# Rework of the schedule and buffers around the delta-rule solve and inverse, the modulation rows, the attention bias tiles and the hand-over to the attention loop

A Trainium2 kernel in Tile, reviewed for correctness before it was run.

## The reference

~~~python
import math
import jax, jax.numpy as jnp
from jax import lax
import numpy as np
D_MODEL = 1024
BATCH = 1
SEQ = 1024
DEPTH = 1
CHUNK = 64
A_HEADS = 8
A_DK = 128
A_DV = 128
A_CONV = 4
A_W = A_HEADS * A_DV
B_HEADS = 16
B_DH = 64
B_W = B_HEADS * B_DH
B_PREV_CHUNKS = 8
B_MAX_REL = 256
B_REL_SIZE = CHUNK - 1 + B_MAX_REL + 1
D_FF = 2816
FFN_CONV = 3
N_BRANCHES = 2
IN_SPLITS = (3 * A_W, 4 * A_W, 4 * A_W + A_HEADS, 4 * A_W + 2 * A_HEADS,
             4 * A_W + 2 * A_HEADS + B_W, 4 * A_W + 2 * A_HEADS + 2 * B_W,
             4 * A_W + 2 * A_HEADS + 3 * B_W)
IN_COLS = 4 * A_W + 2 * A_HEADS + 3 * B_W + N_BRANCHES * D_MODEL
DEEPNORM_ALPHA = (2.0 * DEPTH) ** 0.25
DEEPNORM_BETA = (8.0 * DEPTH) ** -0.25
LN_EPS = 1e-5
RMS_EPS = 1e-6
L2_EPS = 1e-6
NEG_INF = -1e30
kernel_name = "hybrid_deltanet_bandattn_convffn_deepnorm_adaln"
def layernorm(x, g, b):
    xf = x.astype(jnp.float32)
    mu = jnp.mean(xf, axis=-1, keepdims=True)
    var = jnp.mean(jnp.square(xf - mu), axis=-1, keepdims=True)
    y = (xf - mu) * lax.rsqrt(var + LN_EPS) * g.astype(jnp.float32) + b.astype(jnp.float32)
    return y.astype(x.dtype)
def causal_dwconv(x, w):
    k_width, ch = w.shape
    return lax.conv_general_dilated(
        x, w[:, None, :].astype(x.dtype), window_strides=(1,), padding=[(k_width - 1, 0)],
        dimension_numbers=("NWC", "WIO", "NWC"), feature_group_count=ch)
def l2norm(x):
    return x * lax.rsqrt(jnp.sum(jnp.square(x), axis=-1, keepdims=True) + L2_EPS)
def chunk_gated_delta_rule(q, k, v, g, beta):
    b_, s_, h_, dk = q.shape
    dv = v.shape[-1]
    n_chunks = s_ // CHUNK
    def to_chunks(t):
        return t.reshape(b_, n_chunks, CHUNK, h_, -1).transpose(0, 1, 3, 2, 4)
    q, k, v = to_chunks(q), to_chunks(k), to_chunks(v)
    g = g.reshape(b_, n_chunks, CHUNK, h_).transpose(0, 1, 3, 2)
    beta = beta.reshape(b_, n_chunks, CHUNK, h_).transpose(0, 1, 3, 2)
    g = jnp.cumsum(g, axis=-1)
    causal = jnp.tril(jnp.ones((CHUNK, CHUNK), dtype=bool))
    strict = jnp.tril(jnp.ones((CHUNK, CHUNK), dtype=bool), k=-1)
    diff = g[..., :, None] - g[..., None, :]
    decay = jnp.where(causal, jnp.exp(jnp.where(causal, diff, 0.0)), 0.0)
    k_beta = k * beta[..., None]
    v_beta = v * beta[..., None]
    a_low = jnp.where(strict, jnp.einsum("bnhid,bnhjd->bnhij", k_beta, k) * decay, 0.0)
    eye = jnp.eye(CHUNK, dtype=jnp.float32)
    rhs = jnp.concatenate([v_beta, k_beta * jnp.exp(g)[..., None]], axis=-1)
    sol = lax.linalg.triangular_solve(a_low + eye, rhs, left_side=True, lower=True,
                                      unit_diagonal=True)
    u = sol[..., :dv]
    w = sol[..., dv:]
    qk = jnp.where(causal, jnp.einsum("bnhid,bnhjd->bnhij", q, k) * decay, 0.0)
    def step(state, inp):
        q_n, k_n, u_n, w_n, qk_n, g_n = inp
        v_new = u_n - jnp.einsum("bhck,bhkv->bhcv", w_n, state)
        o_n = (jnp.einsum("bhck,bhkv->bhcv", q_n * jnp.exp(g_n)[..., None], state)
               + jnp.einsum("bhij,bhjv->bhiv", qk_n, v_new))
        g_last = g_n[..., -1]
        k_dec = k_n * jnp.exp(g_last[..., None] - g_n)[..., None]
        state = state * jnp.exp(g_last)[..., None, None] + jnp.einsum("bhck,bhcv->bhkv", k_dec, v_new)
        return state, o_n
    xs = tuple(jnp.moveaxis(t, 1, 0) for t in (q, k, u, w, qk, g))
    state0 = jnp.zeros((b_, h_, dk, dv), jnp.float32)
    _, o = lax.scan(step, state0, xs)
    return o.transpose(1, 0, 3, 2, 4).reshape(b_, s_, h_, dv)
def gated_deltanet(qkv, z, beta_raw, a_raw, conv_w, a_log, dt_bias, norm_w):
    b_, s_, _ = qkv.shape
    qkv = jax.nn.silu(causal_dwconv(qkv, conv_w))
    q, k, v = jnp.split(qkv.astype(jnp.float32), 3, axis=-1)
    q = l2norm(q.reshape(b_, s_, A_HEADS, A_DK)) * (A_DK ** -0.5)
    k = l2norm(k.reshape(b_, s_, A_HEADS, A_DK))
    v = v.reshape(b_, s_, A_HEADS, A_DV)
    beta = jax.nn.sigmoid(beta_raw.astype(jnp.float32))
    g = -jnp.exp(a_log.astype(jnp.float32)) * jax.nn.softplus(
        a_raw.astype(jnp.float32) + dt_bias.astype(jnp.float32))
    o = chunk_gated_delta_rule(q, k, v, g, beta)
    o = o * lax.rsqrt(jnp.mean(jnp.square(o), axis=-1, keepdims=True) + RMS_EPS)
    o = o * norm_w.astype(jnp.float32) * jax.nn.silu(z.astype(jnp.float32).reshape(b_, s_, A_HEADS, A_DV))
    return o.reshape(b_, s_, A_W).astype(qkv.dtype)
def chunk_band_attention(q, k, v, rel_bias):
    b_, s_, h_, dh = q.shape
    n_chunks = s_ // CHUNK
    pad = B_PREV_CHUNKS * CHUNK
    band = (B_PREV_CHUNKS + 1) * CHUNK
    k_pad = jnp.pad(k, ((0, 0), (pad, 0), (0, 0), (0, 0)))
    v_pad = jnp.pad(v, ((0, 0), (pad, 0), (0, 0), (0, 0)))
    qi = np.arange(CHUNK)[:, None]
    kj = np.arange(band)[None, :]
    dist = pad + qi - kj
    idx = np.clip(dist, -(CHUNK - 1), B_MAX_REL) + (CHUNK - 1)
    bias = rel_bias.astype(jnp.float32)[:, idx]
    key_chunk = jnp.arange(band) // CHUNK
    scale = dh ** -0.5
    def one_chunk(n):
        q_n = lax.dynamic_slice_in_dim(q, n * CHUNK, CHUNK, axis=1)
        k_n = lax.dynamic_slice_in_dim(k_pad, n * CHUNK, band, axis=1)
        v_n = lax.dynamic_slice_in_dim(v_pad, n * CHUNK, band, axis=1)
        valid = (n - B_PREV_CHUNKS + key_chunk) >= 0
        s = jnp.einsum("bqhd,bkhd->bhqk", q_n, k_n).astype(jnp.float32) * scale + bias
        s = jnp.where(valid, s, NEG_INF)
        p = jax.nn.softmax(s, axis=-1).astype(v.dtype)
        return jnp.einsum("bhqk,bkhd->bqhd", p, v_n)
    out = lax.map(one_chunk, jnp.arange(n_chunks))
    return out.transpose(1, 0, 2, 3, 4).reshape(b_, s_, h_ * dh)
def setup_inputs(seed: int = 0) -> dict:
    key = jax.random.key(seed)
    ks = jax.random.split(key, 24)
    def nrm(k, shape, scale):
        return jax.random.normal(k, shape, jnp.float32) * scale
    L = DEPTH
    x = nrm(ks[0], (BATCH, SEQ, D_MODEL), 1.0)
    c = nrm(ks[1], (BATCH, D_MODEL), 1.0)
    w_ada = nrm(ks[2], (L, D_MODEL, 6 * D_MODEL), D_MODEL ** -0.5)
    b_ada = nrm(ks[3], (L, 6 * D_MODEL), 0.02)
    w_in = nrm(ks[4], (L, D_MODEL, IN_COLS), D_MODEL ** -0.5)
    b_gate = nrm(ks[5], (L, N_BRANCHES * D_MODEL), 0.1)
    conv_a = nrm(ks[6], (L, A_CONV, 3 * A_W), A_CONV ** -0.5)
    a_log = jnp.log(jax.random.uniform(ks[7], (L, A_HEADS), jnp.float32, minval=1.0, maxval=16.0))
    dt = jnp.exp(jax.random.uniform(ks[8], (L, A_HEADS), jnp.float32,
                                    minval=math.log(1e-3), maxval=math.log(1e-1)))
    dt_bias = dt + jnp.log(-jnp.expm1(-dt))
    norm_a = 1.0 + nrm(ks[9], (L, A_DV), 0.05)
    rel_bias = nrm(ks[10], (L, B_HEADS, B_REL_SIZE), 0.2)
    w_branch_a = nrm(ks[11], (L, A_W, D_MODEL), A_W ** -0.5)
    w_branch_b = nrm(ks[12], (L, B_W, D_MODEL), B_W ** -0.5)
    w_o = nrm(ks[13], (L, D_MODEL, D_MODEL), DEEPNORM_BETA * D_MODEL ** -0.5)
    ln1_g = 1.0 + nrm(ks[14], (L, D_MODEL), 0.05)
    ln1_b = nrm(ks[15], (L, D_MODEL), 0.02)
    w_up = nrm(ks[16], (L, D_MODEL, 2 * D_FF), D_MODEL ** -0.5)
    conv_ffn = nrm(ks[17], (L, FFN_CONV, 2 * D_FF), FFN_CONV ** -0.5)
    b_conv_ffn = nrm(ks[18], (L, 2 * D_FF), 0.02)
    w_down = nrm(ks[19], (L, D_FF, D_MODEL), DEEPNORM_BETA * D_FF ** -0.5)
    ln2_g = 1.0 + nrm(ks[20], (L, D_MODEL), 0.05)
    ln2_b = nrm(ks[21], (L, D_MODEL), 0.02)
    return {"x": x, "c": c, "w_ada": w_ada, "b_ada": b_ada, "w_in": w_in, "b_gate": b_gate,
            "conv_a": conv_a, "a_log": a_log, "dt_bias": dt_bias, "norm_a": norm_a,
            "rel_bias": rel_bias, "w_branch_a": w_branch_a, "w_branch_b": w_branch_b, "w_o": w_o,
            "ln1_g": ln1_g, "ln1_b": ln1_b, "w_up": w_up, "conv_ffn": conv_ffn,
            "b_conv_ffn": b_conv_ffn, "w_down": w_down, "ln2_g": ln2_g, "ln2_b": ln2_b}
def reference(x, c, w_ada, b_ada, w_in, b_gate, conv_a, a_log, dt_bias, norm_a, rel_bias,
              w_branch_a, w_branch_b, w_o, ln1_g, ln1_b, w_up, conv_ffn, b_conv_ffn, w_down,
              ln2_g, ln2_b):
    b_, s_, d_ = x.shape
    c_act = jax.nn.silu(c)
    for l in range(DEPTH):
        mod = (c_act @ w_ada[l] + b_ada[l])[:, None, :]
        shift_t, scale_t, gate_t, shift_f, scale_f, gate_f = jnp.split(mod, 6, axis=-1)
        h = x * (1.0 + scale_t) + shift_t
        proj = h @ w_in[l]
        qkv_a, z_a, beta_raw, a_raw, q_b, k_b, v_b, gates = jnp.split(proj, IN_SPLITS, axis=-1)
        o_a = gated_deltanet(qkv_a, z_a, beta_raw, a_raw, conv_a[l], a_log[l], dt_bias[l], norm_a[l])
        o_b = chunk_band_attention(q_b.reshape(b_, s_, B_HEADS, B_DH),
                                   k_b.reshape(b_, s_, B_HEADS, B_DH),
                                   v_b.reshape(b_, s_, B_HEADS, B_DH), rel_bias[l])
        gate_a, gate_b = jnp.split(jax.nn.sigmoid(gates + b_gate[l]), N_BRANCHES, axis=-1)
        merged = gate_a * (o_a @ w_branch_a[l]) + gate_b * (o_b @ w_branch_b[l])
        mix = merged @ w_o[l]
        x = layernorm(DEEPNORM_ALPHA * x + gate_t * mix, ln1_g[l], ln1_b[l])
        h = x * (1.0 + scale_f) + shift_f
        u = causal_dwconv(h @ w_up[l], conv_ffn[l]) + b_conv_ffn[l]
        u_gate, u_val = jnp.split(u, 2, axis=-1)
        ffn = (jax.nn.silu(u_gate) * u_val) @ w_down[l]
        x = layernorm(DEEPNORM_ALPHA * x + gate_f * ffn, ln2_g[l], ln2_b[l])
    return x
_drawn_inputs = setup_inputs
def setup_inputs(seed=0):
    import zlib
    import numpy as np
    out = dict(_drawn_inputs(seed))
    spreads = {}
    factors = {'b_ada': 3.365,
     'b_gate': 8.0,
     'norm_a': 6.548,
     'rel_bias': 8.0,
     'ln1_b': 2.762,
     'b_conv_ffn': 8.0,
     'ln2_b': 2.756}
    for name, (base, spread) in spreads.items():
        noise = np.random.default_rng([zlib.crc32(name.encode()), seed]).standard_normal(out[name].shape)
        drawn = base * np.exp(spread * noise) if base else spread * noise
        out[name] = __import__('jax').numpy.asarray(drawn.astype(out[name].dtype))
    for name, factor in factors.items():
        out[name] = (out[name] * factor).astype(out[name].dtype)
    return out
~~~

## The kernel before

This version passed the check below.

Parts that the change does not touch are left out, as marked.

~~~python
import math
from contextlib import ExitStack, contextmanager, nullcontext
import concourse.bass as bass
import concourse.tile as tile
from concourse import mybir
from concourse.masks import make_identity
from concourse._compat import with_exitstack
F32 = mybir.dt.float32
F32R = mybir.dt.float32r
AF = mybir.ActivationFunctionType
ALU = mybir.AluOpType
AX = mybir.AxisListType
PSUM = bass.MemoryType.PSUM
DRAM = bass.MemoryType.DRAM
P = 128
S = 1024
D = 1024
NK = 8
NT = 8
HA = 8
HB = 16
ALPHA = 2.0 ** 0.25
LN_EPS = 1e-5
RMS_EPS = 1e-6
L2_EPS = 1e-6
NEG = -1e30
PF = 0
PC = 2000
NB = {}
RB = 3
WB = 3
LAG0 = 2
PTR = 0
G0 = 3
HM = 3
GA = (3, 2, 2, 2, 2, 2, 1)
INV0, INV00, INVS, OUT0, OUTS, TAIL0 = 38,180,14,14,8,10
WA, WB0 = 9, 10
EP = (4,12)
OL = (1,3,5)
PO = ((1, 5, 2, 3, 7, 6, 4), (1, 5, 2, 3, 7, 6, 4))
ED = ((4,0),(5,0),(5,1),(6,0))
MS = 6
FILL = (120, 124, 100, 112, 125, 130, 140, 110)
SHARE = (0.17, 0.28, 0.33, 0.22)
TS = (0,1,2)
PL = (0,1,2,3)
XM = (0,2,4,6,7)
XP = (0,2)
_T, _E0, _E1 = ([f"{n}{i}" for i in range(m)] for n, m in (("T", 4), ("A", 7), ("B", 7)))
def _at(group, step_, n, first=0):
    return tuple((group, first + step_ * i) for i in range(n))
OB = (*_T, *_E0[0::2], *_E1[0:4], *_at("GO", 1024, 4))
MA = (_E1[5], _E1[6], _E0[1], _E0[3], _E0[5], "GT", "SA", "SB")
AT = {
# ... lines 56 to 61 left out
    "one": _at("C", 0, 1, 736),
    "tmp": tuple(_T), "dT": _at("G", 0, 1), "fa": _at("G", 0, 1, 1024), "dd": _at("G", 0, 1, 2048),
    "xt": _at("G", 0, 1, 3072), "zd": _at("G", 0, 1, 3584),
    "ft": _at("F", 256, 2), "pr": _at("F", 256, 2, 512), "gt": _at("GG", 512, 2),
    "vn": _at("V", 128, 3), "sn": _at("V", 128, 3, 384), "jk": _at("V", 0, 1, 768),
    **{n: (_E0[i], _E1[i]) for i, n in enumerate(("y0", "y1", "am", "at", "kd", "vs", "sz"))},
    "smss": _at("SM", 16, 2), "smtail": _at("SM", 4, 2, 32),
    **{"sm" + n: _at("SM", 8, 2, 40 + 16 * i)
       for i, n in enumerate(("egl", "kss", "rk", "bk", "bkk", "nbe", "eq", "so", "ro"))},
    "v": (*_T, _E1[5], _E1[6]), "qs": (_E0[0], _E0[1], "GT"), "kh": (_E0[2], _E0[3], "SB"),
    "kl": (_E0[4], _E0[5], "SA"), "ob": (_E0[6],), "ph": (_E1[0], _E1[2]), "pl": (_E1[1], _E1[3]),
    "phx": _at("X", 512, 2), "plx": _at("X", 512, 2, 256),
    "bt": _at("GA", 640, 2), "sb": _at("GA", 640, 4, 1280), "lq": (*_at("FA", 256, 3, 256), ("GA", 3840)),
    "ot": (("FA", 0),), "mx": _at("MX", 4, 8),
    "gb": _at("GB", 512, 2), "macc": _at("M", 0, 1),
    "st": _at("ST", 12, 2), "mv": _at("ST", 4, 4, 36), "gtb": (_E1[0],),
    "r": (_E1[3], ("GL", 0)), "x1": _at("GL", 1024, 2, 1024),
# ... lines 79 to 89 left out
    "gfb": ("B2",), "gb2": ("B0", "B1"), "gb1": ("SA", "B3"), "sq": ("A1", "A3"),
    "acc": _at("ACC", 1024, 8), "xr": _at("XR", 1024, 4),
}
RINGS = {"d": (0, 1, 2), "c": (3, 4), "m": (5, 6), "i": (7,), "px": (3,), "pm": (4,),
# ... lines 94 to 97 left out
class Pool:
    def __init__(self, pool, bufs):
        self.pool, self.bufs, self.count = pool, bufs, {}
    def tile(self, shape, dtype, *, tag, name, bufs=None):
# ... lines 102 to 104 left out
        return self.pool.tile(shape, dtype, tag=f"{tag}_{i % n}", name=name, bufs=1)
@contextmanager
def open_pool(tc, name, bufs=1, **kw):
    with tc.tile_pool(name=name, bufs=1, reuse_waits="tile", **kw) as p:
# ... lines 109 to 116 left out
):
    nc = tc.nc
    PE, DVE, ACT, POOL, SP = nc.tensor, nc.vector, nc.scalar, nc.gpsimd, nc.sync
    dbg = dbg or {}
    def pool(name, **kw):
        return open_pool(tc, name, **kw)
    def dump(key, src):
        if key in dbg:
            SP.dma_start(dbg[key], src)
# ... lines 126 to 143 left out
    def load_split(h, l, src, he, le, a=1, cuts=1):
        raw = W.tile([P, 1024], F32, tag="raw", bufs=RB, name=nm("raw"))
# ... lines 146 to 149 left out
        for i in range(cuts):
            N = slice(1024 // cuts * i, 1024 // cuts * (i + 1))
# ... lines 152 to 160 left out
    oa_d = scr.tile([NK, P, S], F32, tag="oa_d", name="oa_d")
    ob_d = scr.tile([NK, P, S], F32, tag="ob_d", name="ob_d")
    x1_d = scr.tile([NT, P, D], F32, tag="x1_d", name="x1_d")
    rel_d = scr.tile([HB, P, 768], F32, tag="rel_d", name="rel_d")
    mod_d = scr.tile([1, 4 * D], F32, tag="mod_d", name="mod_d")
    gcum_d = scr.tile([HA, S], F32, tag="gcum_d", name="gcum_d")
    qk_d = scr.tile([2, 2 * NK, P, S], F32, tag="qk_d", name="qk_d")
    gates_d = scr.tile([2 * NK, P, S], F32, tag="gates_d", name="gates_d")
    ident = cst.tile([P, P], F32, tag="ident", name="ident")
    make_identity(nc, ident)
    mhalf = cst.tile([P, 2 * NT], F32, tag="mhalf", name="mhalf")
    POOL.memset(mhalf, -0.5)
    ones = cst.tile([P, P], F32, tag="ones", name="ones")
    DVE.memset(ones, 1.0)
    VO = {"c": 0, "b_ada": 8, "b_gate": 56, "b_ffn": 72, "conv_a": 116, "norm": 212,
          "ln1g": 213, "ln1b": 221, "conv_f": 229}
    vt = cst.tile([P, 361], F32, tag="vt", name="vt")
    def col(key, i):
        return vt[:, VO[key] + i:VO[key] + i + 1]
    uid = [0]
# ... lines 181 to 183 left out
    W = ctx.enter_context(pool("W"))
    hpool = ctx.enter_context(pool("hT"))
    hh = hpool.tile([P, NK, S], F32R, tag="hh", name="hh")
    hl = hpool.tile([P, NK, S], F32R, tag="hl", name="hl")
    slots = ctx.enter_context(pool("slots"))
    banks = ctx.enter_context(tc.tile_pool(name="ps", bufs=1, reuse_waits="tile", space=PSUM))
    turn, groups = {}, {}
    def group(key, slot, n, dtype=F32):
        if slot in ("hh", "hl"):
            groups[key] = hpool.tile([P, n], dtype, tag=slot, name=nm(slot))
        else:
            groups[key] = place(slot, [P, n], dtype, slot)
    def place(at, shape, dtype, name):
        if isinstance(at, str):
            if at[0] == "W":
                i = int(at[1:])
                return W.pool.tile(shape, dtype, tag=f"{('raw', 'wh', 'wl')[i // 3]}_{i % 3}", name=nm(name), bufs=1)
            return slots.tile(shape, dtype, tag=at, name=nm(name))
# ... lines 202 to 206 left out
        return v
    def step(ring, seq):
        i = turn.get(ring, 0)
        turn[ring] = i + 1
        return seq[i % len(seq)]
    def ring(key, shape, dtype=F32):
        return place(step(key, AT[key]), shape, dtype, key)
    def pbank(name, ring_):
        b = step("ps_" + ring_, RINGS[ring_])
        return banks.tile([P, 512], F32, tag=f"b{b}", name=name, bufs=1)
    def mtile(name, tag="m"):
        return pbank(name, tag)
    def dhalf(name):
        return pbank(name, "d")
    def wblock(src, a, he=ACT, le=POOL, cuts=1):
        wh = W.tile([P, 1024], F32R, tag="wh", bufs=WB, name=nm("wh"))
        wl = W.tile([P, 1024], F32R, tag="wl", bufs=WB, name=nm("wl"))
# ... lines 224 to 248 left out
    csil = cst.tile([P, NK], F32, tag="csil", name="csil")
# ... lines 250 to 265 left out
    GC = 7 * D + 2 * HA
# ... lines 267 to 312 left out
    LEAD, LAG = 2, LAG0
# ... lines 314 to 327 left out
    for j in range(NK):
# ... lines 329 to 335 left out
        for n in range(2):
            N = slice(512 * n, 512 * n + 512)
# ... lines 338 to 364 left out
    for n in range(2):
        N = slice(512 * n, 512 * n + 512)
# ... lines 367 to 424 left out
    B = [slice(32 * i, 32 * i + 32) for i in range(4)]
# ... lines 426 to 431 left out
    def sm(name, n=NT):
        return ring("sm" + name, [P, n])
    def rsq(v, key, n=NT):
        r_ = sm("r" + key, n)
        POOL.tensor_tensor(r_, v, mhalf[:, 0:n], ALU.pow)
# ... lines 437 to 534 left out
    def blocks_out(h, c):
        am, mm = c["am"], c["mm"]
        fa_d = scr.tile([4, NT, 32, 32], F32, tag="fa_d", bufs=2, name=nm("fa_d"))
# ... lines 538 to 547 left out
    def scores(h, c, g):
        G = slice(4 * g, 4 * g + 4)
# ... lines 550 to 561 left out
    def values(h, c, g):
        pv = mbank("pv")
        for t in range(4):
            lane.transpose(pv[:, t, :], c["vT"][:, 4 * g + t, :], ident)
        for t in range(4):
            u = 4 * g + t
            ACT.activation(c["vs"][:, u, :], pv[:, t, :], AF.Copy, scale=c["bk"][:, u:u + 1])
    def feed(h, n_gates, mods):
        c = cs[h]
        decay(h, c)
        k, q = Conv(h, 1), Conv(h, 0)
# ... lines 573 to 584 left out
        c["vT"] = v.y
        mod = mod_rows(mods[0]) if mods else iter(())
        next(mod, None)
        yield from v.half(0)
        c["am"] = big("am")
        for g in range(2):
            gram(h, c, g)
            yield 4
        blocks_out(h, c)
        if h == 0:
            for key in ("kT", "qT"):
                dump(key, flat(c[key]))
        yield from v.half(1)
        if h == 0:
            dump("vT", flat(c["vT"]))
        c["at"] = big("at")
        for g in range(2):
            scores(h, c, g)
            yield 4
        c["sz"], szw = big("sz"), wblock(kview(w_in2, 3 * D + h * P, P), NK)
        if mods[1:]:
            run(mod)
            mod = mod_rows(mods[1])
            next(mod)
        for n in range(2):
            ps = dhalf(nm("pz"))
            yield from project(ps, szw, n)
            ACT.activation(flat(c["sz"])[:, 512 * n:512 * n + 512], ps, AF.Silu)
            if n == 0:
                for g in range(2):
                    queries(h, c, g)
                    yield 2
                eq = c["eq"] = sm("eq")
                DVE.tensor_scalar(eq, c["ss"][:, NT:], P * RMS_EPS, P * RMS_EPS * L2_EPS, ALU.mult, ALU.add)
                POOL.tensor_tensor(flat(c["qT"]), flat(c["qT"]), flat(c["gb"]), ALU.mult)
        c["vs"] = big("vs")
        for g in range(2):
            values(h, c, g)
            yield 2
        run(mod)
        for i in range(n_gates + 1):
            if i == (h == 1):
                with tc.high_priority(offset=PF):
                    stage_solve(h, c)
            if i < n_gates:
                yield from gate_block(next(gates))
    def stage_solve(h, c):
        fa = c["fa"]
        ft = ring("ft", [P, 8, 32])
        POOL.tensor_copy(ft, tt0)
        for i in range(1, 32):
            pr = ring("pr", [P, 8, 32])
            DVE.tensor_tensor(pr[:, :, 0:i + 1], ft[:, :, 0:i + 1],
                              fa[:, i:i + 1, 0:i + 1].to_broadcast([P, 8, i + 1]), ALU.mult)
            DVE.tensor_reduce(ft[:, :, i:i + 1], pr[:, :, 0:i + 1], AX.X, ALU.add, negate=True)
        fr = ring("pr", [P, 8, 32])
        DVE.transpose(fr.rearrange("p c j -> p (c j)"), ft.rearrange("p c j -> p (c j)"))
        for b in (1, 3, 0, 2):
            for q in range(4):
                dst = dd[B[b], :, 32 * b + 8 * q:32 * b + 8 * q + 8]
                s_ = fr[B[q], :, 8 * b:8 * b + 8].rearrange("p c t -> p t c")
                if q % 2:
                    ACT.copy(dst, s_)
                else:
                    DVE.tensor_copy(dst, s_)
        for b in (1, 3, 0, 2):
            DVE.transpose(dt_[B[b], :, B[b]], dd[B[b], :, B[b]])
    def stage_inverse(h, c):
        am = c["am"]
        B0, B1, B2, B3 = B
        lo_, hi_ = slice(0, 64), slice(64, P)
        def ibank(name, n):
            return mtile(nm(name), "i")[:, 0:NT * n].rearrange("p (t d) -> p t d", t=NT)
        px_ = ibank("pxt", 64)
        for u in range(NT):
            for i, j, o in ((B0, B1, slice(0, 32)), (B2, B3, slice(32, 64))):
                lane.matmul(px_[i, u, o], am[:, u, i], dt_[:, u, j], start=True, stop=True)
        ACT.activation(xt[B0, :, 0:32], px_[B0, :, 0:32], AF.Copy, scale=-1.0)
        ACT.activation(xt[B2, :, 32:64], px_[B2, :, 32:64], AF.Copy, scale=-1.0)
        for b in (B2, B3):
            POOL.tensor_copy(am[b, :, b], dt_[b, :, b])
        POOL.memset(am[B1, :, B0], 0.0)
        POOL.memset(am[B3, :, B2], 0.0)
        for b in (B0, B1):
            POOL.tensor_copy(am[b, :, b], dt_[b, :, b])
        yield
        py = ibank("py", 32)
        for u in range(NT):
            lane.matmul(py[B2, u, :], dd[:, u, B2], xt[:, u, 32:64], start=True, stop=True)
            lane.matmul(py[B0, u, :], dd[:, u, B0], xt[:, u, 0:32], start=True, stop=True)
            lane.matmul(py[B1, u, :], xt[:, u, 0:32], dd[:, u, B0], start=True, stop=True)
        DVE.tensor_copy(am[B2, :, B3], py[B2])
        DVE.tensor_copy(dd[B1, :, B0], py[B1])
        ACT.copy(am[B0, :, B1], py[B0])
        yield
        pz = ibank("pzz", 64)
        for u in range(NT):
            lane.matmul(pz[lo_, u], am[:, u, lo_], am[:, u, hi_], start=True, stop=True)
        ACT.activation(zd[lo_], pz[lo_], AF.Copy, scale=-1.0)
        POOL.memset(am[hi_, :, lo_], 0.0)
        yield
        pT = ibank("pT", 64)
        for u in range(NT):
            lane.matmul(pT[lo_, u], dd[:, u, lo_], zd[:, u], start=True, stop=True)
        DVE.tensor_copy(am[lo_, :, hi_], pT[lo_])
        yield
    def stage_chain(h, c):
        kT, qT, kd, vs, am, at = (c[k] for k in ("kT", "qT", "kd", "vs", "am", "at"))
        st_ = None
        so = c["so"] = sm("so")
        for t in range(NT):
            if t:
                pks = mtile(nm("pks"), "c")
                lane.matmul(pks[:, 0:P], kT[:, t, :], st_, start=True, stop=True)
                DVE.scalar_tensor_tensor(vs[:, t, :], pks[:, 0:P], c["nbe"][:, t:t + 1],
                                         vs[:, t, :], ALU.mult, ALU.add)
                yield
            pv = mtile(nm("pvn"), "c")
            lane.matmul(pv[:, 0:P], am[:, t, :], vs[:, t, :], start=True, stop=True)
            vn = ring("vn", [P, P])
            ACT.copy(vn, pv[:, 0:P])
            yield
            if t < NT - 1:
                pu = mtile(nm("pu"), "c")
                lane.matmul(pu[:, 0:P], kd[:, t, :], vn, start=True, stop=True)
                sn = ring("sn", [P, P])
                if t == 0:
                    DVE.tensor_copy(sn, pu[:, 0:P])
                else:
                    DVE.scalar_tensor_tensor(sn, st_, c["egl"][:, t:t + 1], pu[:, 0:P],
                                             ALU.mult, ALU.add)
            po = mtile(nm("po"), "c")
            lane.matmul(po[:, 0:P], at[:, t, :], vn, start=True, stop=(t == 0))
            if t:
                lane.matmul(po[:, 0:P], qT[:, t, :], st_, start=False, stop=True)
            ACT.copy(at[:, t, :], po[:, 0:P])
            sumsq(so[:, t:t + 1], po[:, 0:P], po[:, 0:P])
            st_ = sn
            yield
    def stage_out(h, c):
        at, sz, so = c["at"], c["sz"], c["so"]
        DVE.scalar_tensor_tensor(so, so, 1.0 / P, c["eq"], ALU.mult, ALU.add)
        ro = rsq(so, "o")
        for t in range(NT):
            DVE.tensor_scalar(at[:, t, :], at[:, t, :], ro[:, t:t + 1], None, ALU.mult)
        yield
        for g in range(2):
            pt_ = mbank("pt", "c")
            for t in range(4):
                lane.transpose(pt_[:, t, :], at[:, 4 * g + t, :], ident)
            szg = flat(sz)[:, 512 * g:512 * g + 512]
            DVE.scalar_tensor_tensor(szg, flat(pt_), col("norm", 0), szg,
                                     ALU.mult, ALU.mult)
            yield
        with tc.issue_after(SP.dma_start(oa_d[h], flat(sz)).ins):
            for b in (2 * h, 2 * h + 1):
                SP.dma_start(
                    rel_d[b][:, 0:767],
                    rel_bias[:, b, :].partition_broadcast(P).rearrange("p o s -> p (o s)"))
        if h == 0:
            dump("oa0", flat(sz))
    Q0 = 4 * D + 2 * HA
    def qk_out(i, N, ps, key):
        hi, lo = (ring(key, [P, N.stop - N.start]).bitcast(F32R) for _ in range(2))
        if i < NK:
            ACT.activation(hi, ps, AF.Copy, scale=0.125)
            DVE.scalar_tensor_tensor(lo, ps, 0.125, f(hi), ALU.mult, ALU.subtract)
        else:
            ACT.copy(hi, ps)
            DVE.tensor_tensor(lo, ps, f(hi), ALU.subtract)
        for u, t_ in enumerate((hi, lo)):
            SP.dma_start(qk_d[u][i][:, N], f(t_))
    def qk_block(i):
        return halves("pqk", Q0 + i * P, lambda n, N, ps: qk_out(i, N, ps, "gt"))
    def gate_block(j):
        if isinstance(j, tuple):
            return qk_block(j[0])
        def use(n, N, ps):
            gt_ = ring("gt", [P, 512])
            ACT.activation(gt_, ps, AF.Tanh, bias=hbg[:, j:j + 1], scale=0.5)
            SP.dma_start(gates_d[j][:, N], gt_)
        return halves("pgt", GC + j * P, use, pend.pop("g", None))
    def mod_rows(cb):
        C = slice(2 * D + 512 * cb, 2 * D + 512 * cb + 512)
        acc = ring("gt", [P, 512])
        for k0 in range(0, NK, 2):
            rv = W.tile([P, 2, 512], F32, tag="raw", bufs=RB, name=nm("raw"))
            SP.dma_start(rv, w_ada2[k0 * P:(k0 + 2) * P, C].rearrange("(k p) n -> p k n", p=P))
            for k in (k0, k0 + 1):
                if k == 0:
                    DVE.tensor_scalar(acc, rv[:, 0, :], csil[:, 0:1], None, ALU.mult)
                else:
                    DVE.scalar_tensor_tensor(acc, rv[:, k - k0, :], csil[:, k:k + 1], acc,
                                             ALU.mult, ALU.add)
        yield
        pr_ = mtile(nm("pmod"), "i")
        lane.matmul(pr_, ones, acc, start=True, stop=True)
        row = ring("gt", [P, 512])[0:1, :]
        SP.dma_start(row, b_ada[:, C])
        DVE.tensor_tensor(row, row, pr_[0:1, :], ALU.add)
        SP.dma_start(mod_d[:, 512 * cb:512 * cb + 512], row)
    cs = [{} for _ in range(HA)]
    gates = iter([*range(1, 2 * NK), *((i,) for i in EP)])
    def run(stream):
        for _ in stream:
            pass
    def wave(stream, offset):
        with tc.high_priority(offset=offset):
            return next(stream, "end") != "end"
    run(gate_block(0))
    run(feed(0, G0, ()))
    lane.pinned = True
    older = None
    for h in range(HA - 1):
        fill, done = feed(h + 1, GA[h], (h, HA - 1)[:1 + (h == HM)]), 0
        total = 4 * 48 + 48 * GA[h] + 32 + 4
        if older is None:
            waves = []
        else:
            waves = [(older, OUT0), (older, OUT0 + OUTS), (older, OUT0 + 2 * OUTS)]
        inv, chain = stage_inverse(h, cs[h]), stage_chain(h, cs[h])
        i0 = INV0 if h else INV00
        waves += [(inv, i0 + INVS * i) for i in range(4)]
        c0 = i0 + 4 * INVS
        gaps = [WB0 if i % 3 == 0 else WA for i in range(22)]
        pos = [sum(gaps[:i]) for i in range(23)]
        waves += [(chain, c0 + (total - TAIL0 - c0) * p / pos[-1]) for p in pos]
        for stream, at_ in waves:
            while done < at_:
                done += next(fill, total)
            wave(stream, PC)
        while wave(chain, PC):
            pass
        if older is not None:
            while wave(older, PC):
                pass
        run(fill)
        older = stage_out(h, cs[h])
    oah, oal = hh, hl
    oahk = [oah[:, k, :] for k in range(NK)]
    oalk = [oal[:, k, :] for k in range(NK)]
    vts, ma, keys_low = {}, {}, []
    class Head:
        def __init__(self, h):
            self.h, self.p, self.e = h, h // 2, h % 2
            self.qs, self.kh = ring("qs", [P, S], F32R), ring("kh", [P, S], F32R)
            if h < 3:
                keys_low.append(ring("kl", [P, S], F32R))
                POOL.memset(f(keys_low[h][64:P, :]), 0.0)
            self.kl = keys_low[h % 3]
            self.bt = None
        def queries(self, N, src):
            qs = self.qs
            ACT.activation(qs[0:64, N], src, AF.Copy, scale=0.125)
            DVE.scalar_tensor_tensor(qs[64:P, N], src, 0.125, f(qs[0:64, N]), ALU.mult, ALU.subtract)
        def keys(self, N, src, at):
            kh, kl = self.kh, self.kl
            ACT.copy(kh[at:at + 64, N], src)
            ACT.copy(kh[64 - at:P - at, N], src)
            DVE.tensor_tensor(kl[0:64, N], src, f(kh[at:at + 64, N]), ALU.subtract)
        def load(self):
            E = slice(64 * self.e, 64 * self.e + 64)
            q, k = self.p, NK + self.p
            for dst, u, i in ((self.qs[0:64], 0, q), (self.kh[0:64], 0, k), (self.qs[64:P], 1, q),
                              (self.kh[64:P], 0, k), (self.kl[0:64], 1, k)):
                SP.dma_start(f(dst), qk_d[u][i][E])
        def bias(self):
            bt = self.bt = ring("bt", [P, 640])
            src = rel_d[self.h].rearrange("r s -> (r s)")[127:127 + 767 * P].rearrange("(p s) -> p s", p=P)
            for c in (slice(384, 640), slice(0, 384)):
                SP.dma_start(bt[:, c], src[:, c])
            POOL.memset(bt[0:64, 576:640], NEG)
            POOL.memset(bt[64:128, 0:64], NEG)
    heads = {}
    def head(h):
        if h not in heads:
            heads[h] = Head(h)
        return heads[h]
    def first_pair(key):
        def load():
            return wblock(kview(w_in2, Q0 + (key == "k") * D, P), NK, cuts=2)
        def body(w):
            for n in range(2):
                N = slice(512 * n, 512 * n + 512)
                ps = pbank(nm("pqk"), "qkv")
                yield from project(ps, w, n)
                for e in range(2):
                    if key == "q":
                        head(e).queries(N, ps[64 * e:64 * e + 64, :])
                    else:
                        head(e).keys(N, ps[64 * e:64 * e + 64, :], 64 * e)
        return load, body, True, -1
    def late(i):
        def body(w):
            for n in range(2):
                ps = pbank(nm("pqk"), "qkv")
                yield from project(ps, w, n)
                for c in (0, 256):
                    qk_out(i, slice(512 * n + c, 512 * n + c + 256), ps[:, c:c + 256], "lq")
        return lambda: wblock(kview(w_in2, Q0 + i * P, P), NK, cuts=2), body, True, -1
    def v_proj(g):
        def load():
            return [wblock(w_in2[4 * P * i:4 * P * i + 4 * P,
                                 Q0 + 2 * D + 256 * g:Q0 + 2 * D + 256 * g + 256].rearrange(
                                     "(k p) n -> p k n", p=P), 4, cuts=2) for i in range(2)]
        def body(w):
            for t in range(NT):
                ps = pbank(nm("pv"), "qkv")
                for k in range(NK):
                    wh, wl = w[k // 4]
                    for r, a in ((hh, wh), (hh, wl), (hl, wh)):
                        lane.matmul(ps[:, 0:256], r[:, k, t * P:t * P + P], a[:, k % 4, :],
                                    start=(k == 0 and r is hh and a is wh),
                                    stop=(k == NK - 1 and r is hl))
                        yield 0.52
                if t == 0:
                    for q in range(2):
                        vts[2 * g + q] = [ring("v", [P, 4, 2, P], F32R) for _ in range(2)]
                for q in range(2):
                    dst = vts[2 * g + q][t // 4][:, t % 4]
                    src = ps[:, P * q:P * q + P].rearrange("p (e d) -> p e d", e=2)
                    ACT.copy(dst[:, :, 0:64], src)
                    DVE.tensor_tensor(dst[:, :, 64:P], src, f(dst[:, :, 0:64]), ALU.subtract)
        return load, body
    def branch_a_in():
        def body(_):
            for k in range(NK):
                load_split(oahk[k], oalk[k], oa_d[k], ACT, POOL if k in OL else DVE)
            yield 0
        return lambda: None, body
    def branch_a(j):
        def body(w):
            ma[j] = place(MA[j], [P, S], F32, "ma")
            for n in range(2):
                N = slice(512 * n, 512 * n + 512)
                ps = pbank(nm("pbr"), "a")
                yield from project(ps, w, n)
                gt_ = ma[j][:, N]
                SP.dma_start(gt_, gates_d[j][:, N])
                DVE.scalar_tensor_tensor(gt_, gt_, 1.0, ps, ALU.add, ALU.mult)
            for k in {5: (0, 1), 6: (2, 3, 4), 7: (5, 6, 7)}.get(j, ()):
                load_split(obh[k], obl[k], ob_d[k], ACT, DVE)
        return lambda: wblock(kview(wbr[0], j * P, P), NK, cuts=2), body
    group_no = [-1]
    def fills(items):
        ws = {}
        def load(i):
            while i < len(items) and i not in ws:
                ws[i] = items[i][0]()
                if items[i][2]:
# ... lines 935 to 946 left out
    class Group:
        def __init__(self, hd, t0):
# ... lines 949 to 952 left out
            n = len(both)
            self.at = {(j, t): 2 * i + t - t0 for i, j in enumerate(both) for t in self.ts}
            if n == 4:
                self.at.update({b: 8 + i for i, b in enumerate(one)})
                self.parts = [[(j, t) for j in both] for t in self.ts] + [one]
            elif n == 3:
                self.at[one[0]] = 7
                self.parts = [[(j, t0) for j in both], [(j, t0 + 1) for j in both] + one]
            else:
                self.at[one[0]] = 2
                self.parts = [[(both[0], t0), (both[0], t0 + 1), one[0]]]
        def scores(self):
            res = []
            for t in self.ts:
                n = (min(t, 4) + 1) * P
                nb = 1 if n <= 512 else 2
                res += [lambda a=(t, n, nb, i): self.score(*a) for i in range(nb)]
            return res
        def score(self, t, n, nb, i):
# ... lines 972 to 991 left out
        def turn(self, i):
# ... lines 993 to 1000 left out
            if at[0] >= 8:
                self.extra = [ring(k, [P, 2, P], F32R) for k in ("phx", "plx")]
                ph, pl = self.extra
                B = slice(0, 2)
            else:
                ph, pl = self.pieces
                B = slice(at[0], at[-1] + 1, at[1] - at[0])
            ACT.copy(ph[:, B, :], pp)
            DVE.tensor_tensor(pl[:, B, :], pp, f(ph[:, B, :]), ALU.subtract)
        def output(self):
# ... lines 1011 to 1016 left out
            for ji, (j, t, n) in enumerate(todo):
                i = self.at[j, t]
                src = self.pieces if i < 8 else self.extra
                i %= 8
                pm = [v[:, i:i + n, :].rearrange("p b q -> p (b q)") for v in src]
                w = vts[p][j // 4][:, j % 4, e, :]
                q0, end = (t - t0) * P, ji == len(todo) - 1
                for pi in ((0, 1), (1, 0))[end]:
                    m = 64 if pi else P
                    lane.matmul(po[0:m, q0:q0 + n * P], w[:, 0:m], pm[pi], start=(ji == 0 and pi == 0),
                                stop=(end and pi == 0))
            a0, b0 = 64 * e, 64 - 64 * e
            tmp = ring("ot", [P, 256])
            N = slice(P * t0, P * t0 + 256)
            ACT.copy(tmp[a0:a0 + 64, :], po[b0:b0 + 64, 0:256])
            DVE.tensor_tensor(obs[p][a0:a0 + 64, N], po[a0:a0 + 64, 0:256], tmp[a0:a0 + 64, :], ALU.add)
            if e == 1 and t0 % 4 == 2:
                H = slice(P * t0 - 256, P * t0 + 256)
# ... lines 1035 to 1037 left out
    def vals(g):
        return *v_proj(g), True, 16 * g - 8 if g else -1
    items = [first_pair("q"), first_pair("k"), vals(0), late(1), late(9), late(2), late(10), late(3), vals(1), late(11),
             late(5), vals(2), late(13), late(6), late(14), vals(3), late(7), late(15), (*branch_a_in(), False, -1)]
    items += [(*branch_a(j), True, a) for j, a in enumerate((49, 49, 55, 55, 55, 59, 59, 59))]
    fill, done = fills(items), 0
    def fill_to(x):
        nonlocal done
        while done < x:
            u = next(fill, 1e9)
            if u is None:
                return
            done += u
    h, total = HA - 1, 4 * 48 + 100
    group("FA", "FT", 1024)
    group("MX", "ST", 52)
    waves = [(older, OUT0 + OUTS * i) for i in range(3)]
    inv, chain, last = stage_inverse(h, cs[h]), stage_chain(h, cs[h]), stage_out(h, cs[h])
    waves += [(inv, INV0 + INVS * i) for i in range(4)]
    c0 = INV0 + 4 * INVS
    waves += [(chain, c0 + (total - TAIL0 - c0) * p / pos[-1]) for p in pos]
    ready = {}
    def begin(g):
        ready[g] = Group(head(0), 2 * g)
        for s_ in ready[g].scores():
            s_()
    starts = {len(waves) - 8: 0, len(waves) - 4: 1}
    for i, (stream, at_) in enumerate(waves):
        if i == 7:
            group("GA", "G", 4096)
            head(0).bias()
        fill_to(at_)
        wave(stream, PC)
        if i in starts:
            begin(starts[i])
    for stream in (older, chain):
        while wave(stream, PC):
            pass
    fill_to(total)
    group("X", _E1[4], 1024, F32R)
    now = ready[0]
    wave(last, PC)
    done, owed = 0, None
    for g in range(8 * NK):
        h, q = divmod(g, 4)
        p, e = divmod(h, 2)
        then = None
        if g + 1 < 8 * NK:
            h1, q1 = divmod(g + 1, 4)
            then = ready.pop(g + 1, None) or Group(head(h1), 2 * q1)
        T, sc = now.turns(), then.scores() if then and g else []
        seq = [T[0], *sc[:1], *([owed] if owed else []), *sc[1:2], *T[1:2], *sc[2:], *T[2:]]
        if q == 0 and h < HB - 1:
            seq.insert(0, head(h + 1).bias)
            if h:
                seq.insert(0, head(h + 1).load)
        if g == 0:
            seq += [lambda: wave(last, PC)] * 3
        group_no[0] = g - 1
        share = SHARE[q] / 2
        start_ = sum(FILL[:p]) + FILL[p] * (e / 2 + sum(SHARE[:q]) / 2)
        for i, w in enumerate(seq):
            w()
            if w is owed or owed is None:
                group_no[0] = g
            fill_to(start_ + FILL[p] * share * (i + 1) / len(seq))
        owed, now = now.output, then
    owed()
    group_no[0] = 8 * NK
    lane.pinned = False
    group("GO", "G", 4096, F32R)
    group("M", _E1[4], 1024)
    group("GB", "FT", 1024)
    group("ST", "ST", 52)
    obh, obl = ([place(o, [P, S], F32R, "ob") for o in OB[i::2]] for i in range(2))
    for _ in fill:
        pass
    wo = []
    mh, ml = (t_.rearrange("p k s -> p (k s)").rearrange("p (t k q) -> p t k q", t=NT, k=NK)
              for t_ in (hh, hl))
    for j in range(NK):
        w = wblock(kview(wbr[1], j * P, P), NK)
        for n in range(2):
            N = slice(512 * n, 512 * n + 512)
            ps = pbank(nm("pbr"), "b")
            mm_fm(ps, w, obh, obl, n)
            gt_ = ring("gb", [P, 512])
            SP.dma_start(gt_, gates_d[NK + j][:, N])
            DVE.scalar_tensor_tensor(gt_, gt_, 1.0, ps, ALU.add, ALU.mult)
            POOL.tensor_tensor(gt_, gt_, ma[j][:, N], ALU.add)
            T4 = slice(4 * n, 4 * n + 4)
            split(mh[:, T4, j, :], ml[:, T4, j, :], gt_.rearrange("p (t q) -> p t q", t=4), ACT, DVE)
            if "merged" in dbg:
                SP.dma_start(dbg["merged"][j * P:j * P + P, N], gt_)
        if j % 2 == 1 or j == NK - 1:
            for k in ([j // 2] if j < NK - 1 else range(3, NK)):
                at_ = MA[2 * k:2 * k + 2] if k < 4 else OB[2 * k - 8:2 * k - 6]
                a, b = (place(o, [P, D], F32R, "wo") for o in at_)
                load_split(a, b, w_o2[k * P:k * P + P, :], ACT, DVE)
                wo.append((a, b))
    def bcast(key, src):
        t_ = ring(key, [P, D])
        SP.dma_start(t_, src.partition_broadcast(P).rearrange("p o n -> p (o n)"))
        return t_
    mark = {}
    def stats(halves):
# ... lines 1144 to 1150 left out
        return mv
    def norm(r, n_out, cuts):
        mv = stats([r[:, 0:512], r[:, 512:1024]])
        mark["norm"] = DVE.scalar_tensor_tensor(mv[:, 3:4], mv[:, 0:1], -1.0, mv[:, 2:3],
# ... lines 1155 to 1174 left out
    aff = cst.tile([P, 24], F32, tag="aff", name="aff")
# ... lines 1176 to 1197 left out
    for t in range(NT):
# ... lines 1199 to 1203 left out
        for n in range(2):
            N = slice(512 * n, 512 * n + 512)
# ... lines 1206 to 1224 left out
    OPS = {1: ("A11", "B11"), 2: ("A12", "B21"), 3: ("S4", "B22"), 4: ("A22", "T4"),
           5: ("S1", "T1"), 6: ("S2", "T2"), 7: ("S3", "T3")}
    ADD, SUB = ALU.add, ALU.subtract
    NP = 22
    g_d = scr.tile([NP, P, S], F32, tag="g_d", name="g_d")
# ... lines 1230 to 1256 left out
    class Up:
# ... lines 1258 to 1296 left out
        def product(self, m):
# ... lines 1298 to 1310 left out
            getattr(self, f"after{m}")(ps)
        def row(self, m):
            if self.c[m] is None:
                self.c[m] = ring("cc", [P, S])
# ... lines 1315 to 1322 left out
        def total(self):
            if hasattr(self, "u") and hasattr(self, "y"):
                self.t = ring("u2", [P, 512])
                DVE.tensor_tensor(self.t, self.y, self.u, ADD)
                for fn in self.done.values():
                    fn()
        def later(self, key, fn):
            if hasattr(self, "t"):
                fn()
# ... lines 1332 to 1425 left out
    class Row:
        def __init__(self, p, h):
# ... lines 1428 to 1433 left out
            split(*self.w, raw_w, ACT, DVE)
        def add(self, i, ps, ns, first=False, last=False):
            for u, v in ((0, 0), (0, 1), (1, 0)):
                for n in ns:
# ... lines 1438 to 1440 left out
    HEAD, TAIL = ((2, 2), (4, 1)), (4, 8)
# ... lines 1442 to 1525 left out
_INS = ['x', 'c', 'w_ada', 'b_ada', 'w_in', 'b_gate', 'conv_a', 'a_log', 'dt_bias', 'norm_a',
        'rel_bias', 'w_branch_a', 'w_branch_b', 'w_o', 'ln1_g', 'ln1_b', 'w_up', 'conv_ffn',
        'b_conv_ffn', 'w_down', 'ln2_g', 'ln2_b']
_OUTS = [((1, 1024, 1024), 'float32')]
def kernel(**inputs):
# ... lines 1531 to 1538 left out
    for name in _INS:
        a = _np.ascontiguousarray(inputs[name])
        arrays[f"in_{name}_dram"] = a
        args.append(nc.dram_tensor(f"in_{name}_dram", a.shape, _mybir.dt.from_np(a.dtype), kind="ExternalInput").ap())
    for i, (shape, dtype) in enumerate(_OUTS):
        dt = _mybir.dt.from_np(_np.dtype(dtype))
        args.append(nc.dram_tensor(f"out_{i}_dram", shape, dt, kind="ExternalOutput").ap())
# ... lines 1546 to 1551 left out
~~~

## The change

The change shortens the critical stretches of the delta-rule heads and smooths the hand-over to band attention. The block copies of the solve become their own stage, placed as a wave. The 64×64 inverse products are spread over both partition halves, so each PSUM tile needs half the columns and ACT and DVE share the evacuation. Modulation rows 6 and 7 move into the branch-A projections, and the early query/key blocks are computed sooner. The NEG corners of the bias tiles are written once per slot, the second key copy becomes a DMA, and projection work is interleaved with the last head's output stage.

~~~diff
--- before.py
+++ after.py
@@ -31,18 +31,18 @@
 WB = 3
 LAG0 = 2
 PTR = 0
 G0 = 3
-HM = 3
 GA = (3, 2, 2, 2, 2, 2, 1)
 INV0, INV00, INVS, OUT0, OUTS, TAIL0 = 38,180,14,14,8,10
 WA, WB0 = 9, 10
 EP = (4,12)
 OL = (1,3,5)
 PO = ((1, 5, 2, 3, 7, 6, 4), (1, 5, 2, 3, 7, 6, 4))
 ED = ((4,0),(5,0),(5,1),(6,0))
 MS = 6
-FILL = (120, 124, 100, 112, 125, 130, 140, 110)
+HEAD0 = 12
+FILL = (140, 124, 100, 112, 125, 130, 140, 110)
 SHARE = (0.17, 0.28, 0.33, 0.22)
 TS = (0,1,2)
 PL = (0,1,2,3)
 XM = (0,2,4,6,7)
@@ -601,12 +601,8 @@
         for g in range(2):
             scores(h, c, g)
             yield 4
         c["sz"], szw = big("sz"), wblock(kview(w_in2, 3 * D + h * P, P), NK)
-        if mods[1:]:
-            run(mod)
-            mod = mod_rows(mods[1])
-            next(mod)
         for n in range(2):
             ps = dhalf(nm("pz"))
             yield from project(ps, szw, n)
             ACT.activation(flat(c["sz"])[:, 512 * n:512 * n + 512], ps, AF.Silu)
@@ -636,10 +632,12 @@
             pr = ring("pr", [P, 8, 32])
             DVE.tensor_tensor(pr[:, :, 0:i + 1], ft[:, :, 0:i + 1],
                               fa[:, i:i + 1, 0:i + 1].to_broadcast([P, 8, i + 1]), ALU.mult)
             DVE.tensor_reduce(ft[:, :, i:i + 1], pr[:, :, 0:i + 1], AX.X, ALU.add, negate=True)
-        fr = ring("pr", [P, 8, 32])
+        fr = c["fr"] = ring("pr", [P, 8, 32])
         DVE.transpose(fr.rearrange("p c j -> p (c j)"), ft.rearrange("p c j -> p (c j)"))
+    def stage_blocks(h, c):
+        fr = c["fr"]
         for b in (1, 3, 0, 2):
             for q in range(4):
                 dst = dd[B[b], :, 32 * b + 8 * q:32 * b + 8 * q + 8]
                 s_ = fr[B[q], :, 8 * b:8 * b + 8].rearrange("p c t -> p t c")
@@ -648,8 +646,9 @@
                 else:
                     DVE.tensor_copy(dst, s_)
         for b in (1, 3, 0, 2):
             DVE.transpose(dt_[B[b], :, B[b]], dd[B[b], :, B[b]])
+        yield
     def stage_inverse(h, c):
         am = c["am"]
         B0, B1, B2, B3 = B
         lo_, hi_ = slice(0, 64), slice(64, P)
@@ -676,18 +675,23 @@
         DVE.tensor_copy(am[B2, :, B3], py[B2])
         DVE.tensor_copy(dd[B1, :, B0], py[B1])
         ACT.copy(am[B0, :, B1], py[B0])
         yield
-        pz = ibank("pzz", 64)
+        sides = (lo_, hi_)
+        def pairs(name):
+            return mtile(nm(name), "i")[:, 0:256].rearrange("p (t d) -> p t d", d=64)
+        pz = pairs("pzz")
         for u in range(NT):
-            lane.matmul(pz[lo_, u], am[:, u, lo_], am[:, u, hi_], start=True, stop=True)
-        ACT.activation(zd[lo_], pz[lo_], AF.Copy, scale=-1.0)
+            lane.matmul(pz[sides[u % 2], u // 2], am[:, u, lo_], am[:, u, hi_], start=True, stop=True)
+        for i in range(2):
+            ACT.activation(zd[lo_, i::2], pz[sides[i]], AF.Copy, scale=-1.0)
         POOL.memset(am[hi_, :, lo_], 0.0)
         yield
-        pT = ibank("pT", 64)
+        pT = pairs("pT")
         for u in range(NT):
-            lane.matmul(pT[lo_, u], dd[:, u, lo_], zd[:, u], start=True, stop=True)
-        DVE.tensor_copy(am[lo_, :, hi_], pT[lo_])
+            lane.matmul(pT[sides[u % 2], u // 2], dd[:, u, lo_], zd[:, u], start=True, stop=True)
+        ACT.copy(am[lo_, 0::2, hi_], pT[lo_])
+        DVE.tensor_copy(am[lo_, 1::2, hi_], pT[hi_])
         yield
     def stage_chain(h, c):
         kT, qT, kd, vs, am, at = (c[k] for k in ("kT", "qT", "kd", "vs", "am", "at"))
         st_ = None
@@ -763,11 +767,11 @@
             gt_ = ring("gt", [P, 512])
             ACT.activation(gt_, ps, AF.Tanh, bias=hbg[:, j:j + 1], scale=0.5)
             SP.dma_start(gates_d[j][:, N], gt_)
         return halves("pgt", GC + j * P, use, pend.pop("g", None))
-    def mod_rows(cb):
+    def mod_rows(cb, key="gt"):
         C = slice(2 * D + 512 * cb, 2 * D + 512 * cb + 512)
-        acc = ring("gt", [P, 512])
+        acc = ring(key, [P, 512])
         for k0 in range(0, NK, 2):
             rv = W.tile([P, 2, 512], F32, tag="raw", bufs=RB, name=nm("raw"))
             SP.dma_start(rv, w_ada2[k0 * P:(k0 + 2) * P, C].rearrange("(k p) n -> p k n", p=P))
             for k in (k0, k0 + 1):
@@ -778,14 +782,14 @@
                                              ALU.mult, ALU.add)
         yield
         pr_ = mtile(nm("pmod"), "i")
         lane.matmul(pr_, ones, acc, start=True, stop=True)
-        row = ring("gt", [P, 512])[0:1, :]
+        row = ring(key, [P, 512])[0:1, :]
         SP.dma_start(row, b_ada[:, C])
         DVE.tensor_tensor(row, row, pr_[0:1, :], ALU.add)
         SP.dma_start(mod_d[:, 512 * cb:512 * cb + 512], row)
     cs = [{} for _ in range(HA)]
-    gates = iter([*range(1, 2 * NK), *((i,) for i in EP)])
+    gates = iter([1, 2, 3, *((i,) for i in EP), *range(4, 2 * NK)])
     def run(stream):
         for _ in stream:
             pass
     def wave(stream, offset):
@@ -795,16 +799,17 @@
     run(feed(0, G0, ()))
     lane.pinned = True
     older = None
     for h in range(HA - 1):
-        fill, done = feed(h + 1, GA[h], (h, HA - 1)[:1 + (h == HM)]), 0
+        fill, done = feed(h + 1, GA[h], (h - 1,) if h else ()), 0
         total = 4 * 48 + 48 * GA[h] + 32 + 4
         if older is None:
             waves = []
         else:
             waves = [(older, OUT0), (older, OUT0 + OUTS), (older, OUT0 + 2 * OUTS)]
         inv, chain = stage_inverse(h, cs[h]), stage_chain(h, cs[h])
         i0 = INV0 if h else INV00
+        waves = [(stage_blocks(h, cs[h]), 0)] + waves if h else [(stage_blocks(h, cs[h]), i0 - 22)]
         waves += [(inv, i0 + INVS * i) for i in range(4)]
         c0 = i0 + 4 * INVS
         gaps = [WB0 if i % 3 == 0 else WA for i in range(22)]
         pos = [sum(gaps[:i]) for i in range(23)]
@@ -822,9 +827,9 @@
         older = stage_out(h, cs[h])
     oah, oal = hh, hl
     oahk = [oah[:, k, :] for k in range(NK)]
     oalk = [oal[:, k, :] for k in range(NK)]
-    vts, ma, keys_low = {}, {}, []
+    vts, ma, keys_low, mods_late = {}, {}, [], []
     class Head:
         def __init__(self, h):
             self.h, self.p, self.e = h, h // 2, h % 2
             self.qs, self.kh = ring("qs", [P, S], F32R), ring("kh", [P, S], F32R)
@@ -839,9 +844,9 @@
             DVE.scalar_tensor_tensor(qs[64:P, N], src, 0.125, f(qs[0:64, N]), ALU.mult, ALU.subtract)
         def keys(self, N, src, at):
             kh, kl = self.kh, self.kl
             ACT.copy(kh[at:at + 64, N], src)
-            ACT.copy(kh[64 - at:P - at, N], src)
+            SP.dma_start(f(kh[64 - at:P - at, N]), f(kh[at:at + 64, N]))
             DVE.tensor_tensor(kl[0:64, N], src, f(kh[at:at + 64, N]), ALU.subtract)
         def load(self):
             E = slice(64 * self.e, 64 * self.e + 64)
             q, k = self.p, NK + self.p
@@ -849,13 +854,12 @@
                               (self.kh[64:P], 0, k), (self.kl[0:64], 1, k)):
                 SP.dma_start(f(dst), qk_d[u][i][E])
         def bias(self):
             bt = self.bt = ring("bt", [P, 640])
+            lo_, hi_ = slice(0, 64), slice(64, P)
             src = rel_d[self.h].rearrange("r s -> (r s)")[127:127 + 767 * P].rearrange("(p s) -> p s", p=P)
-            for c in (slice(384, 640), slice(0, 384)):
-                SP.dma_start(bt[:, c], src[:, c])
-            POOL.memset(bt[0:64, 576:640], NEG)
-            POOL.memset(bt[64:128, 0:64], NEG)
+            for r, c in ((lo_, slice(384, 576)), (hi_, slice(384, 640)), (lo_, slice(0, 384)), (hi_, slice(64, 384))):
+                SP.dma_start(bt[r, c], src[r, c])
     heads = {}
     def head(h):
         if h not in heads:
             heads[h] = Head(h)
@@ -908,9 +912,9 @@
         return load, body
     def branch_a_in():
         def body(_):
             for k in range(NK):
-                load_split(oahk[k], oalk[k], oa_d[k], ACT, POOL if k in OL else DVE)
+                load_split(oahk[k], oalk[k], oa_d[k], ACT, POOL if k in OL else DVE, cuts=2)
             yield 0
         return lambda: None, body
     def branch_a(j):
         def body(w):
@@ -921,8 +925,13 @@
                 yield from project(ps, w, n)
                 gt_ = ma[j][:, N]
                 SP.dma_start(gt_, gates_d[j][:, N])
                 DVE.scalar_tensor_tensor(gt_, gt_, 1.0, ps, ALU.add, ALU.mult)
+            if j in (4, 6):
+                mods_late.append(mod_rows(j // 2 + 4, "gb"))
+                next(mods_late[-1])
+            if j in (5, 7):
+                run(mods_late[-1])
             for k in {5: (0, 1), 6: (2, 3, 4), 7: (5, 6, 7)}.get(j, ()):
                 load_split(obh[k], obl[k], ob_d[k], ACT, DVE)
         return lambda: wblock(kview(wbr[0], j * P, P), NK, cuts=2), body
     group_no = [-1]
@@ -1050,9 +1059,9 @@
             done += u
     h, total = HA - 1, 4 * 48 + 100
     group("FA", "FT", 1024)
     group("MX", "ST", 52)
-    waves = [(older, OUT0 + OUTS * i) for i in range(3)]
+    waves = [(stage_blocks(h, cs[h]), 0)] + [(older, OUT0 + OUTS * i) for i in range(3)]
     inv, chain, last = stage_inverse(h, cs[h]), stage_chain(h, cs[h]), stage_out(h, cs[h])
     waves += [(inv, INV0 + INVS * i) for i in range(4)]
     c0 = INV0 + 4 * INVS
     waves += [(chain, c0 + (total - TAIL0 - c0) * p / pos[-1]) for p in pos]
@@ -1062,10 +1071,14 @@
         for s_ in ready[g].scores():
             s_()
     starts = {len(waves) - 8: 0, len(waves) - 4: 1}
     for i, (stream, at_) in enumerate(waves):
-        if i == 7:
+        if i == 8:
             group("GA", "G", 4096)
+            for o in AT["bt"]:
+                corner = place(o, [P, 640], F32, "bt")
+                POOL.memset(corner[0:64, 576:640], NEG)
+                POOL.memset(corner[64:P, 0:64], NEG)
             head(0).bias()
         fill_to(at_)
         wave(stream, PC)
         if i in starts:
@@ -1077,8 +1090,9 @@
     group("X", _E1[4], 1024, F32R)
     now = ready[0]
     wave(last, PC)
     done, owed = 0, None
+    fill_to(HEAD0)
     for g in range(8 * NK):
         h, q = divmod(g, 4)
         p, e = divmod(h, 2)
         then = None
@@ -1091,9 +1105,10 @@
             seq.insert(0, head(h + 1).bias)
             if h:
                 seq.insert(0, head(h + 1).load)
         if g == 0:
-            seq += [lambda: wave(last, PC)] * 3
+            seq = [head(1).bias, T[0], lambda: fill_to(done + 6), lambda: wave(last, PC), lambda: fill_to(done + 6),
+                   lambda: wave(last, PC), lambda: fill_to(done + 6)]
         group_no[0] = g - 1
         share = SHARE[q] / 2
         start_ = sum(FILL[:p]) + FILL[p] * (e / 2 + sum(SHARE[:q]) / 2)
         for i, w in enumerate(seq):
~~~

## The check

The check is the build for the chip, then a run in the instruction-level simulator with its race detector on. The run must end, and the outputs must be finite and agree with the reference within bounds. The ways it can end:

A. it passes
B. a data race: two accesses to the same memory (SBUF, PSUM or DRAM) that nothing orders, a PSUM bank conflict among them
C. a semaphore race: a wait that different increments can meet, or an increment or clear that is not ordered with a wait and can change what the wait sees
D. deadlock or hang: instructions wait on each other for ever, whether the build finds the cycle, the simulator stops, or the run times out
E. NaN or inf turns up in an output or on the way
F. wrong values: finite, but they differ from the reference by more than the check allows
G. a read of memory that was never written or still holds another tile's data, or an access out of bounds
H. the build refuses the kernel: no space, an operand or instruction that the hardware rules do not allow, or a check of the builder such as low-precision accumulation
I. the chip stops the program with an error

## The review, before the run

**Last head's output stage (highest risk).** `stage_out` is a generator with three yields: one after the `ro` scaling and one after each of the two transpose groups. The code after the third yield issues `SP.dma_start(oa_d[h], flat(sz))` and fills `rel_d[b]` for `b in (2 * h, 2 * h + 1)`. Reaching it takes four `next` calls.

Heads 0 to 6 get three waves and then `while wave(older, PC)`, so they finish. Head 7 is `last`. Before the change it got one `wave(last, PC)` ahead of the loop and `[lambda: wave(last, PC)] * 3` at `g == 0`, which makes four. The new list has two `lambda: wave(last, PC)`, so the total is three.

The generator stops at its third yield. No later visible line advances it; the drain `for stream in (older, chain)` does not include it. Three writes are therefore never issued: `oa_d[7]`, `rel_d[14]` and `rel_d[15]`.

The readers remain. `branch_a_in` calls `load_split(oahk[k], oalk[k], oa_d[k], ...)` for k = 7. `head(14).bias` and `head(15).bias` read `rel_d`. Both DRAM tiles have other writers, so the build has little reason to object, and with no writer there is no race. The simulator's fill for unwritten memory is NaN. It enters the scores of heads 14 and 15, and the contraction over k = 7 in every branch-A output.

**Rest of the `g == 0` list.** Dropping `T[1:]` is safe. For `t0 = 0` there is one shared key tile, so `self.parts` has one entry. `head(1).bias` is kept.

**`fr` across stages.** `pr` has two slots and each solve takes 32, so `fr` always lands in the second. It is overwritten at the next head's `i = 2`. `stage_blocks(h)` runs at wave 0, or at 158 for head 0. The next solve comes after about 192 units or more, and the inverse starts at 180 for head 0. If `group("FA", "FT", 1024)` reuses that slot, its first write is an `lq` tile near unit 220, after `stage_blocks(7)` at 0. Safe.

**Inverse.** `pairs` gives [128, 4, 64]. Even `u` goes to partitions 0–63 and odd `u` to 64–127, at `u // 2`. The writes `zd[lo_, i::2]` and `am[lo_, 1::2, hi_]` match that mapping, and all of `pz` and `pT` is written. Each product is a single start/stop matmul. The PSUM page of the Trainium skill clears bits per bank and quadrant without touching data, so neighbouring results survive. ACT and DVE read different quadrants of `pT`. Copies across partition halves already exist (`tmp` from `po`).

**Bias corners.** Lower rows are loaded over columns 0–575 and upper rows over 64–639. The memsets cover the two missing corners in both `AT["bt"]` slots. `sb` starts at 1280, so nothing overwrites them. The guard `i == 8` is right with one extra leading wave: `G` is last used by the inverse at waves 4 to 7.

**Modulation rows.** Heads give cb 0 to 5; `j // 2 + 4` gives 6 and 7. All eight are written before use. The `gb` ring needs `group("GB", ...)`. About 292 + 981 of 1455 fill units are used by the end of the loop, and branch 4 ends 38 units later, so its `mod_rows` runs in the final drain, after the group exists. Bank 7 is free there.

**Gate order.** 3 + 2 + 12 = 17 items against 3 + 14 consumed. Safe.

**Keys DMA.** Source and destination are disjoint partition halves, and `load` already writes `kh` through `f(...)` DMAs.

**Least trust:** the `g == 0` sequence. The remaining doubt is whether the unwritten DRAM is reported as NaN or as a read of unwritten memory.

A 4%, B 2%, C 1%, D 4%, E 52%, F 6%, G 25%, H 5%, I 1%

Forecast: E

## The result

The version produced NaN or inf.

~~~text
NonfiniteError: rel_d_63 has 12288 nan elements, 100%
~~~

## The repair

A later version passed the same check. Against the failing version:

~~~diff
--- before.py
+++ after.py
@@ -1101,19 +1101,19 @@
             then = ready.pop(g + 1, None) or Group(head(h1), 2 * q1)
         T, sc = now.turns(), then.scores() if then and g else []
         seq = [T[0], *sc[:1], *([owed] if owed else []), *sc[1:2], *T[1:2], *sc[2:], *T[2:]]
         if q == 0 and h < HB - 1:
             seq.insert(0, head(h + 1).bias)
             if h:
                 seq.insert(0, head(h + 1).load)
         if g == 0:
             seq = [head(1).bias, T[0], lambda: fill_to(done + 6), lambda: wave(last, PC), lambda: fill_to(done + 6),
-                   lambda: wave(last, PC), lambda: fill_to(done + 6)]
+                   lambda: wave(last, PC), lambda: wave(last, PC), lambda: fill_to(done + 6)]
         group_no[0] = g - 1
         share = SHARE[q] / 2
         start_ = sum(FILL[:p]) + FILL[p] * (e / 2 + sum(SHARE[:q]) / 2)
         for i, w in enumerate(seq):
             w()
             if w is owed or owed is None:
                 group_no[0] = g
             fill_to(start_ + FILL[p] * share * (i + 1) / len(seq))
         owed, now = now.output, then
~~~

## Why

**The fault.** `stage_out` yields three times: once after the `ro` scaling loop and once at the end of each of the two `for g in range(2)` passes. The block starting `with tc.issue_after(SP.dma_start(oa_d[h], flat(sz)).ins):` comes after the third. A generator runs that block only on its fourth `next`, and `wave` performs one `next` per call.

For heads 0 to 6 the stream is `older`. It gets three waves and then a draining loop, `while wave(older, PC):` or, in the tail, `for stream in (older, chain):`. For head 7 the stream is `last`, and no loop drains it.

Before the change, `last` got one `wave(last, PC)` ahead of the group loop and `seq += [lambda: wave(last, PC)] * 3` at `g == 0`, four in all. The new `g == 0` list contains `lambda: wave(last, PC)` twice, so the total is three. The generator stays suspended at its third `yield`.

**What is never issued.** With h = 7, the store to `oa_d[7]` and the fills of `rel_d[b]` for `b in (2 * h, 2 * h + 1)`, that is `rel_d[14]` and `rel_d[15]`. These slices stay unwritten while other heads write the rest of the same DRAM tiles.

**The message.** `bias` first loads `bt[r, c]` from `src[r, c]` with `(lo_, slice(384, 576))`, which is 64 rows by 192 columns, or 12288 elements. The other three loads are 16384, 24576 and 20480 elements. So the reported size fits the first bias load of a head whose `rel_d` rows were never written, and "100%" fits a whole head missing.

Column 767, which the fill `[:, 0:767]` leaves out, is not the cause. Element (p, s) of `src` is column 127 − p + s of row p, and with s at most 639 that stays within 0 to 766.

Head 14's load precedes head 15's in code order. The message itself does not say which of the two was caught.

**The repair.** Its only edit adds a second adjacent `lambda: wave(last, PC)`. The total becomes 1 + 3 = 4, so the fourth `next` runs the block and issues all three writes. It sits at `g == 0`, well ahead of `head(14).bias` in code order. This cures the fault; it does not hide it, because the missing data is now written. Nothing else differs, so the other parts of the change (`stage_blocks`, the paired inverse, the bias corners, the later modulation rows, the keys DMA) passed the same check as they stand.

A drain such as `while wave(last, PC): pass` after the list would also reach the end of the generator whatever the number of yields (not run).

**Not settled.** `oa_d[7]` was unwritten too and is read by `load_split(oahk[k], oalk[k], oa_d[k], ...)`. Why the simulator met `rel_d` first is not shown. The order depends on the scheduler and on fill units computed in lines left out.

## On a chip

Yes, by the code: the three stores are never issued on any machine, so branch A would use whatever DRAM held for head 7's output, and attention heads 14 and 15 would add stale bytes as their bias. The result would be wrong or non-finite depending on those contents. Nothing shown says what unwritten DRAM holds on a chip.

## The review in hindsight

The review named the cause and chose the right letter. The deciding step was counting resumptions against yields: "Reaching it takes four `next` calls", then "The new list has two `lambda: wave(last, PC)`, so the total is three", and closing the escape by noting that the drain `for stream in (older, chain)` does not include `last`. It also listed the exact orphaned slices, `oa_d[7]`, `rel_d[14]` and `rel_d[15]`, and their readers.

One point was looser than it could have been. It followed the NaN into "the scores of heads 14 and 15", while the message names `rel_d` itself, with a count that fits the source of the first bias load. Sizing the four loads in `bias` would have given 12288 for that load before any run.

The parts it called safe, among them the inverse pairing and the bias corners, stayed unchanged in the version that passed.

## What to carry to other kernels

When a generator is resumed by hand, count the yields it passes, a `yield` in a loop once for each pass, and where code stands after the last yield check that it gets one more `next` than that, because that code runs only on the extra call. Recount whenever a change rewrites the list that drives it, and check whether a draining loop covers that stream. Here the lost tail held the only stores to some DRAM slices, and other slices of the same tile being written did not prevent a NaN read. Matching the element count of a NaN message against each load's shape can narrow down the load.
